# A change to a kernel

A Trainium2 kernel in raw Bass. Each change is traced through the code before it is run; then its result is given, and at the end why.

## The inputs

From the reference program:

~~~python
D_MODEL = 1024
BATCH = 1
SEQ = 512
DEPTH = 1
N_META = 16
HEAD_DIM = 64
SWA_Q_HEADS = D_MODEL // (2 * HEAD_DIM)
SWA_KV_HEADS = max(SWA_Q_HEADS // 4, 1)
SWA_GROUP = SWA_Q_HEADS // SWA_KV_HEADS
FOX_HEADS = D_MODEL // (2 * HEAD_DIM)
SWA_Q_W = SWA_Q_HEADS * HEAD_DIM
SWA_KV_W = SWA_KV_HEADS * HEAD_DIM
FOX_W = FOX_HEADS * HEAD_DIM
D_MIX = SWA_Q_W + FOX_W
OFF_QA = SWA_Q_W
OFF_KA = OFF_QA + SWA_KV_W
OFF_VA = OFF_KA + SWA_KV_W
OFF_QB = OFF_VA + FOX_W
OFF_KB = OFF_QB + FOX_W
OFF_VB = OFF_KB + FOX_W
D_PROJ = OFF_VB + FOX_HEADS
WINDOW = 128
BLOCK = 128
N_BUCKETS = 32
MAX_DISTANCE = 128
D_FF = -(-8 * D_MODEL // (3 * 256)) * 256
EPS = 1e-6
NEG_INF = -1e30
DEPTH_2 = 2
CONF_WIDTH = 512
CONF_KERNEL = 31
SC_WIDTH = 512
SC_KERNEL = 3
MLA_HEADS = 8
QK_NOPE = 64
QK_ROPE = 32
V_HEAD = 64
Q_LORA = 384
KV_LORA = 256
MLA_WIDTH = MLA_HEADS * V_HEAD
ROPE_THETA = 10000.0
Q_BLOCK = 128
N_BRANCH = 3
LN_EPS = 1e-5
RMS_EPS = 1e-6
ADA_SCALE = 0.5
def setup_inputs(seed=0):
    out = dict(first_inputs(seed))
    for name, value in second_inputs(seed + 1).items():
        if name != "x":
            out[name + "_2"] = value
    return out
def setup_inputs(seed=0):
    import zlib
    import numpy as np
    out = dict(_drawn_inputs(seed))
    spreads = {}
    factors = {'sinks': 8.0,
     'b_ada_2': 4.742,
     'conv_a_w_2': 3.335,
     'conv_a_b_2': 8.0,
     'ln_a_g_2': 8.0,
     'ln_a_b_2': 8.0,
     'w_a_out_2': 3.112,
     'q_norm_g_2': 8.0,
     'kv_norm_g_2': 8.0,
     'w_uq_2': 8.0,
     'w_ukv_2': 5.327,
     'w_c_out_2': 5.282}
    for name, (base, spread) in spreads.items():
        noise = np.random.default_rng([zlib.crc32(name.encode()), seed]).standard_normal(out[name].shape)
        drawn = base * np.exp(spread * noise) if base else spread * noise
        out[name] = __import__('jax').numpy.asarray(drawn.astype(out[name].dtype))
    for name, factor in factors.items():
        out[name] = (out[name] * factor).astype(out[name].dtype)
    return out
~~~

## The kernel

This version passes the check below. Parts that the changes do not touch are left out, as marked.

~~~python
import math
from contextlib import ExitStack
import numpy as np
import concourse.bass as bass
from concourse import mybir
ALU = mybir.AluOpType
ACT = mybir.ActivationFunctionType
AX = mybir.AxisListType
F32 = mybir.dt.float32
F32R = mybir.dt.float32r
I32 = mybir.dt.int32
P = 128
# ... lines 13 to 15 left out
KD = D // P
# ... lines 17 to 19 left out
KF = FF // P
# ... lines 21 to 23 left out
KC = CA // P
# ... lines 25 to 35 left out
L_BANK1 = 3 + 2 + 4 + 4 + 6
L_LAT, L_CG, L_UQ, L_UKV, L_A, L_B, L_M, L_WO = 0, 3, 5, 7, 8, 14, 22, 40
SLOTS2 = 44
N_SLOTS = SLOTS1 + LAYERS * SLOTS2
ROW_W, ROW_M = 384, 272
ROW = ROW_W + ROW_M
V_BADA, V_CAW = 0, 24
V_CAB = V_CAW + KC * TAPS
V_LAG, V_LAB = V_CAB + KC, V_CAB + 2 * KC
V_CBW = V_LAB + KC
V_QG = V_CBW + KC * CB
V_KG = V_QG + 3
V_LG, V_LB = V_KG + 2, V_KG + 2 + KD
NV2 = V_LB + KD
def tri(b):
    return b * (b + 1) // 2
class Tally:
    def __init__(self, base=0):
        self.base, self.n = base, 0
    def add(self, k=1):
        self.n += k
    def val(self, extra=0):
        return self.base + (self.n + extra)
class Fills:
    def __init__(self, base0=0, base1=0):
        self.f = [Tally(base0), Tally(base1)]
    def take(self, b):
        self.f[b].add()
        return self.f[b].val()
class Chain:
    def __init__(self, eng, sem, base=0):
        self.eng, self.sem, self.base, self.n = eng, sem, base, 0
    def mark(self, ins):
        ins.then_inc(self.sem, 1)
        self.n += 1
        return self.n
    def need(self, mark):
        self.eng.wait_ge(self.sem, self.base + mark)
    def link(self, ins):
        self.need(self.mark(ins))
TF1, TF2 = 3 + NB + 1 + 3 + 6 + 6 + KF + 2 * KD - 1, 68
FILL1 = (5 + 3 + 4 + 4 + KF + 1, 4 + 3 + 4 + 4 + KF + 1)
FILL2 = 56
EARLY = KD // 2
SQ1, SQ2 = 5 * KD, 5 + 2 * KC + EARLY + KD
SPREADS1 = 5
SQUARES2 = 5 + KC + KD + 2
# ... lines 83 to 88 stand in the diff
S_Q2, S_QA, S_OF, S_OW = 6, 7, 9, 11
Q2_TILES, QA_TILES, OF_TILES = 2, 4, 8
DENSE_STEPS = KD * (Q2_TILES + QA_TILES) + 4 * OF_TILES
FIRST_STEPS = 7
def dense_until(j):
    return FIRST_STEPS + -(-(j + 1) * (DENSE_STEPS - FIRST_STEPS) // BATCHES)
def dense_step(i):
    n1 = KD * (Q2_TILES + QA_TILES)
    if i < n1:
        t = i // KD
        return t, i % KD, KD, S_Q2 + t // 2, t % 2
    t = (i - n1) // 4
    return Q2_TILES + QA_TILES + t, (i - n1) % 4, 4, S_OF + t // 4, t % 4
def tiles_ended(j):
    return [dense_step(i)[0] for i in range(dense_until(j - 1), dense_until(j))
            if dense_step(i)[1] == dense_step(i)[2] - 1]
SPLITS = {j0 + k: (g, k) for j0, g in ((2, 8), (9, 9), (15, 10), (22, 11), (27, 12)) for k in range(4)}
def batch_head(j):
    return 2 * (j // 4) + j % 2
def batch_blocks(j):
    first = j // 2 % 2 == 0
    if j < FOX_BATCHES:
        return (0, 3) if first else (1, 2)
    return (0, 1) if first else (2, 3)
def batch_keys(j, b):
    return NM + P * (b + 1 if j < FOX_BATCHES else min(b, 1) + 1)
def batch_columns(j):
    first, second = batch_blocks(j)
    n1, n2 = batch_keys(j, first), batch_keys(j, second)
    c2 = T - NM if j < FOX_BATCHES and second == 3 else T
    return ((first, n1, 0, 0), (second, n2, c2, n1))
def batch_turned(j):
    first, second = batch_blocks(j)
    if j >= FOX_BATCHES:
        return ((0, 0), (1, 0), (1, 1)) if second == 1 else ((2, 1), (2, 2), (3, 2), (3, 3))
    if second == 3:
        return ((0, 0), (3, 0), (3, 1), (3, 2), (3, 3))
    return ((1, 0), (2, 0), (1, 1), (2, 1), (2, 2))
def program(nc, a, out):
    ctx = ExitStack()
    with ctx:
        base = (nc.sbuf_base + 31) // 32 * 32
        at = [base]
        def sb_at(name, shape, dt, offset):
            assert offset + 4 * int(np.prod(shape[1:])) <= nc.sbuf_usable_end // 32 * 32, name
            return nc.alloc_sbuf_tensor_at(name, shape, dt, offset=offset)
        def sb(name, shape, dt=F32, offset=None):
# ... lines 136 to 167 left out
        sq = sb("sq", [P, 2, T])
        acc = sb("acc", [P, T])
        R = sb("R", [P, T])
# ... lines 171 to 257 left out
        sig = sq[:, 0, :]
# ... lines 259 to 282 left out
        ps = ctx.enter_context(nc.psum_tensor("ps", [P, 8 * T], F32))
        def bank(b, n=T, p0=0, p1=P, c0=0):
# ... lines 285 to 302 left out
        bank_read = [sem("bank_read0"), sem("bank_read1")]
        sq_ready = sem("sq_ready")
        sq_added = sem("sq_added")
        sum_full = sem("sum_full")
        diag_done = sem("diag_done")
        r_spread = sem("r_spread")
        mean_added = sem("mean_added")
        mean_full = sem("mean_full")
# ... lines 311 to 316 left out
        rt_done = sem("rt_done")
# ... lines 318 to 389 left out
        h_scaled = sem("h_scaled")
# ... lines 391 to 410 left out
        def _(pool):
# ... lines 412 to 424 left out
            def add_up(n, norm, tiles):
                if not (isinstance(norm, int) and norm == 0):
                    pool.wait_ge(consts_in, 16 * N_CONST)
                    pool.wait_ge(sum_full, norm)
# ... lines 429 to 431 left out
                nc.gpsimd.tensor_tensor(acc[:, :], first, second, ALU.add).then_inc(sq_added, 2)
                for j, (src, ready, count) in enumerate(tiles[2:]):
                    pool.wait_ge(ready, count)
                    pool.wait_ge(sq_added, n + (j + 2))
                    nc.gpsimd.tensor_tensor(acc[:, :], acc[:, :], src, ALU.add).then_inc(sq_added, 1)
            def squares(k0, n, ready):
                return [(sq[:, (k0 + j) % 2, :], sq_ready, ready + (j + 1)) for j in range(n)]
# ... lines 439 to 465 left out
            for L in range(LAYERS):
                n, norm = SQ1 + SQ2 * L, NORM1 + NORM2 * L
                nsq = SQ1 + SQUARES2 * L
# ... lines 469 to 472 left out
                pool.wait_ge(sq_added, n + 5)
# ... lines 474 to 479 left out
                add_up(n + (5 + 2 * KC), norm + 4,
                       [(h[:, j, :], bank_read[j % 2], FILL1[j % 2] + FILL2 * L + (FILL2 - 5 + j // 2 + 1))
                        for j in range(EARLY)])
                add_up(n + (5 + 2 * KC + EARLY), norm + 5, squares(0, KD - 2, nsq + (5 + KC)))
                pool.wait_ge(sum_full, norm + 7)
                pool.sem_inc(sq_added, 2)
        @block.tensor
        def _(pe):
# ... lines 488 to 516 left out
            def sums(norm, n_added):
                pe.wait_ge(sq_added, n_added)
                if not (isinstance(norm, int) and norm == 0):
                    pe.wait_ge(rt_done, norm)
                nc.tensor.matmul(bank(B_ST), ones[:, :], acc[:, :], start=True, stop=True).then_inc(sum_full, 1)
            def token_sums(norm, n_added, late, b):
                pe.wait_ge(sq_added, n_added)
                if norm:
                    pe.wait_ge(rt_done, norm)
                for t in range(NB):
                    last = nc.tensor.matmul(bank(b, 1, c0=t), acc[:, t * P:(t + 1) * P], ones[:, 0:1], start=t == 0,
                                            stop=not late and t == NB - 1)
                for i in late:
                    pe.wait_ge(sq_ready, KD * norm + i + 1)
                    for t in range(NB):
                        last = nc.tensor.matmul(bank(b, 1, c0=t), sq[:, i % 2, t * P:(t + 1) * P], ones[:, 0:1],
                                                start=False, stop=i == KD - 1 and t == NB - 1)
                last.then_inc(sum_full, 1)
# ... lines 535 to 840 left out
                            if q == 0 and kk == 0:
                                down_bank(j)
                            last = product(kk, j)
                    last.then_inc(slot_done, 1)
                else:
                    pe.wait_ge(al_done, 2 * q + 2)
                    for c in range(2):
                        cs = slice(HC * c, HC * (c + 1))
                        for j in range(KD):
                            if c == 1:
                                if j == 3:
                                    down_sums(0, 0)
                                if j == 5:
                                    down_spread(0, 0)
                                pe.wait_ge((even_y, odd_y)[j % 2], j // 2 + 1)
                            for kk in range(2):
                                r = 2 * (q % 2) + kk
                                whi, wlo = w(g, kk * D + j * P)
                                last = mm3(bank(j, HC), whi, wlo, act_h[:, r, cs], act_l[:, r, cs],
                                           c == 1 and kk == 0, kk == 1)
                            last.then_inc(slot_done if c == 1 and j == KD - 1 else tile_full, 1)
            def down_sums(c, b):
                n = KD * (3 + c)
                pe.wait_ge(sq_added, n + (KD - 2))
                pe.wait_ge(rt_done, 3 + c)
                pe.wait_ge(bank_read[c], FILL1[c])
                for i, src in enumerate((acc[:, :], sq[:, 0, :], sq[:, 1, :])):
                    if i:
                        pe.wait_ge(sq_ready, n + (KD - 2 + i))
                    for t in range(2):
                        last = nc.tensor.matmul(bank(b, 1, c0=t), src[:, HC * c + t * P:HC * c + (t + 1) * P],
                                                ones[:, 0:1], start=i == 0 and t == 0, stop=i == 2 and t == 1)
                last.then_inc(sum_full, 1)
            def down_spread(c, b):
                pe.wait_ge(diag_done, 4 + c)
                for t in range(2):
                    last = nc.tensor.matmul(bank(b, P, c0=P * t), ones[:, :], tmp[:, 1, HC * c + t * P:HC * c + (t + 1) * P],
                                            start=True, stop=True)
                last.then_inc(r_spread, 1)
            pe.wait_ge(rt_done, 3)
            for q in range(KF // 2):
                down_slot(q)
            for b in range(2):
                fills.take(b)
            assert (fills.f[0].n, fills.f[1].n) == FILL1, (fills.f[0].n, fills.f[1].n)
            def block_sums(b, src, c, start, stop=False):
                for t in range(2):
# ... lines 888 to 909 stand in the diff
                    for t in range(2):
                        last = nc.tensor.matmul(bank(B_O + c, P, c0=HC * i + P * t), ones[:, :],
                                                tmp[:, i, HC * c + t * P:HC * c + (t + 1) * P], start=True, stop=True)
                last.then_inc(r_spread, 1)
            for L in range(LAYERS):
                fills = Fills(FILL1[0] + FILL2 * L, FILL1[1] + FILL2 * L)
                G = SLOTS1 + SLOTS2 * L
                nsum = NORM1 + NORM2 * L
                nadd = SQ1 + SQ2 * L
                split0 = SP1 - KD + SP2 * L
                for b in range(2):
                    fills.take(b)
                split_ready(G)
                if L == 0:
                    pe.wait_ge(late_y, 4)
                for c in range(2):
                    cs = slice(HC * c, HC * (c + 1))
                    for k in range(KD):
                        if c == 0 and k == 3:
                            if L:
# ... lines 930 to 936 stand in the diff
                                down_spread(1, 1)
                        pe.wait_ge(x_lo, 2 * KD * L + (KD * c + k + 1))
                        for i in range(4):
                            if c == 0 and i == 2:
                                split_ready(G + 1, k // 2)
                            whi, wlo = w(G + i // 2, k * 2 * P + i % 2 * P)
                            last = mm3(bank(2 + i, HC, c0=HC * c), whi, wlo, Xh[:, k, cs], Xl[:, k, cs],
                                       k == 0, k == KD - 1)
                            if c == 1 and k == KD - 1:
                                last.then_inc(tile_full if i % 2 == 0 else slot_done, 1)
                split_ready(G + 2)
                for j in range(2):
                    fills.f[j].add(2)
                    for k in range(KD):
                        whi, wlo = w(G + 2, k * 2 * P + j * P)
                        last = mm3(bank(LAT_BANK[4 + j]), whi, wlo, Xh[:, k, :], Xl[:, k, :], k == 0, k == KD - 1)
                    last.then_inc(tile_full if j == 0 else slot_done, 1)
                    if j == 0:
                        sums(nsum, nadd + 3)
                pair_slot(G + L_CG, fills)
                sums(nsum + 1, nadd + 5)
                pair_slot(G + (L_CG + 1), fills)
                for s in range(2):
                    g = G + (L_UQ + s)
                    split_ready(g)
                    if s == 0:
                        pe.wait_ge(lo_done, split0 + (KD + 3))
                    for j in range(4):
                        wait_fill(fills, j % 2, 0 if s == 0 and j < 2 else 1)
                        for k in range(3):
                            whi, wlo = w(g, k * 4 * P + j * P)
                            last = mm3(bank(j), whi, wlo, lat_h[:, k, :], lat_l[:, k, :], k == 0, k == 2)
                        last.then_inc(slot_done if j == 3 else tile_full, 1)
                g = G + L_UKV
                split_ready(g)
                pe.wait_ge(lo_done, split0 + (KD + 5))
                for j in range(4):
                    wait_fill(fills, j % 2, 0 if j < 2 else 1)
                    for k in range(2):
                        whi, wlo = w(g, k * 4 * P + j * P)
                        last = mm3(bank(j), whi, wlo, lat_h[:, 3 + k, :], lat_l[:, 3 + k, :], k == 0, k == 1)
                    last.then_inc(tile_full, 1)
                for t in range(NB):
                    wait_fill(fills, t % 2, 1)
                    for k in range(2):
                        whi, wlo = w(g, D + k * T, T)
                        last = mm3(bank(VC_BANK[t]), lat_h[:, 3 + k, t * P:(t + 1) * P], lat_l[:, 3 + k, t * P:(t + 1) * P],
# ... lines 984 to 1013 left out
                        for k in range(b + 1):
                            for e in range(2):
                                last = nc.tensor.matmul(bank(B_O, P, DH * e, DH * (e + 1), c0=P * b),
                                                        Vc[:, k, DH * (hd - 1 + e):DH * (hd + e)],
                                                        PTc[e][:, P * (tri(b) + k):P * (tri(b) + k + 1)],
                                                        start=k == 0, stop=k == b)
                    last.then_inc(pv2_done, 1)
                for s in range(L_A + HEADS, L_M):
                    pair_slot(G + s, fills)
                def y_slot(s, yh, yl, ready, follows=False):
                    split_ready(G + s)
                    for j in range(4):
                        wait_fill(fills, j % 2, 1 if follows or j >= 2 else 0)
                        for k in range(KC):
                            if j == 0:
                                pe.wait_ge(lo_done, split0 + (ready - KC + 1 + k))
                            whi, wlo = w(G + s, k * 4 * P + j * P)
                            last = mm3(bank(j), whi, wlo, yh[:, k, :], yl[:, k, :], k == 0, k == KC - 1)
                        last.then_inc(slot_done if j == 3 else tile_full, 1)
                for br, (yh, yl) in enumerate(((yc_h, yc_l), (yb_h, yb_l))):
                    for half in range(2):
                        s = L_M + 6 * br + 3 * half
                        pair_slot(G + s, fills)
                        pair_slot(G + (s + 1), fills)
                        y_slot(s + 2, yh, yl, KD + 5 + KC * (br + 1))
                for s in range(4):
                    pair_slot(G + (L_M + 12 + s), fills)
                    if s < 2:
                        sums(nsum + (2 + s), nadd + (5 + KC * (s + 1)))
                for s in range(2):
                    y_slot(L_M + 16 + s, ya_h, ya_l, KD + 5 + 3 * KC, s == 1)
                for s in range(4):
                    g = G + (L_WO + s)
                    split_ready(g)
                    if s == 3:
                        continue
                    for j in range(2):
                        wait_fill(fills, j)
                        for k in range(KD):
                            if s == 0 and j == 0:
                                pe.wait_ge(lo_done, split0 + (KD + 5 + 3 * KC + k + 1))
                            if 2 * s + j == EARLY and k == KD - 1:
                                sums(nsum + 4, nadd + (5 + 2 * KC + EARLY))
                            whi, wlo = w(g, k * 2 * P + j * P)
                            last = mm3(bank(j), whi, wlo, Xh[:, k, :], Xl[:, k, :], k == 0, k == KD - 1)
                        last.then_inc(tile_full if j == 0 else slot_done, 1)
                for c in range(2):
                    cs = slice(HC * c, HC * (c + 1))
# ... lines 1062 to 1070 stand in the diff
                        last.then_inc(slot_done if c == 1 and j == 1 else tile_full, 1)
                if L + 1 == LAYERS:
                    half_sums(L, 1)
                    half_spread(L, 1)
                assert fills.f[0].n == FILL2 and fills.f[1].n == FILL2, (fills.f[0].n, fills.f[1].n)
        @block.scalar
        def _(sc):
            def act_(o_, i_, f, **kw):
                return nc.scalar.activation(o_, i_, f, **kw)
            def slot_hi(g, part=None):
                if g >= N_SLOTS:
                    return
                sc.wait_ge(w_landed[g % NBUF], 16 * (g // NBUF + 1))
                if g >= NBUF:
                    sc.wait_ge(slot_done, g - NBUF + 1)
                c = slice(0, SLOT) if part is None else slice(part * SLOT // 4, (part + 1) * SLOT // 4)
                last = act_(w_hi[:, g % NBUF, c], w_raw[:, g % NBUF, c], ACT.Copy)
                last.then_inc(w_hi_done, 4 if part is None else 1)
            def square(src, n, k, width=D):
                if not (isinstance(n, int) and n < 2):
                    sc.wait_ge(sq_added, n - 1)
                act_(sq[:, k % 2, :], src, ACT.Square, scale=width ** -0.5).then_inc(sq_ready, 1)
            def root(norm, e=0):
                sc.wait_ge(sum_full, norm + 1)
                act_(R[:, :], bank(B_ST), ACT.Sqrt, bias=eps[:, e:e + 1]).then_inc(rt_done, 1)
            def hi(dst, n, k, src=None):
                sc.wait_ge(t_ready, n + 1)
                act_(dst, tmp[:, k % 2, :] if src is None else src, ACT.Copy).then_inc(hi_done, 1)
            def full(tf, g, last):
                if last:
                    sc.wait_ge(slot_done, g + 1)
                else:
                    tf.add()
                    sc.wait_ge(tile_full, tf.val())
            tf = Tally()
            sc.dma_start(metaT[:, :, :], a["metaT"]).then_inc(meta_in, 16)
            sc.dma_start(wf[:, :, :], a["wf"]).then_inc(meta_in, 16)
            sc.dma_start(tab[0:32, :], a["rel_bias"]).then_inc(tables_in, 16)
            sc.dma_start(tab[32:33, :], a["outside"]).then_inc(tables_in, 16)
            sc.dma_start(onehot[:, :], a["onehot"]).then_inc(tables_in, 16)
            def bias_row(hd):
                sc.wait_ge(brow_full, hd + 1)
                act_(brow[:, hd, 0:ROW_W], bank(4, ROW_W), ACT.Copy)
                act_(brow[:, hd, ROW_W:ROW], bank(5, ROW_M), ACT.Copy).then_inc(brow_done, 1)
            def token_root(norm, b):
                sc.wait_ge(sum_full, norm + 1)
                act_(rs[:, :], bank(b, NB), ACT.Sqrt, bias=eps[:, 0:1]).then_inc(rt_done, 1)
            sc.wait_ge(init_done, 1)
# ... lines 1119 to 1181 left out
            act_(rope_q[:, :], sq[:, 0, :], ACT.Sin).then_inc(rope_done, 1)
# ... lines 1183 to 1251 left out
            for s in range(S_OW, S_GU):
                for j in range(4):
                    full(tf, s, j == 3)
                    n = 4 * (s - S_OW) + j
                    sc.wait_ge(bank_read[j % 2], FILL1[j % 2] - KF - 4 + n // 2)
# ... lines 1257 to 1270 left out
            act_(R[:, :], bank(B_O), ACT.Copy).then_inc(r_copied, 1)
# ... lines 1272 to 1278 left out
            f0, f1 = FILL1[0] - KF, FILL1[1] - KF
            for t in range(KF):
                if t:
                    slot_hi(S_GU + t + 2)
                sc.wait_ge(bank_read[0], f0 + t)
                sc.wait_ge(bank_read[1], f1 - 2 + t)
                act_(sgate[:, t % 2, :], tmp[:, t % 2, :], ACT.Silu).then_inc(sgate_done, 1)
                if t >= KF - 2:
                    down_hi(t - (KF - 2))
            tf.add(KF)
            sc.wait_ge(bank_read[1], FILL1[1] - 1)
            for q in range(1, KF // 2):
                slot_hi(S_DOWN + q + 1)
                if q > 1:
                    down_hi(q)
            act_(warm[:, :], eps[:, 0:1], ACT.Sqrt)
            def down_square(j, c):
                cs = slice(HC * c, HC * (c + 1))
                if c == 0:
                    full(tf, SLOTS1 - 1, False)
                    src = bank(j, HC)
                else:
                    if j < 2:
                        sc.wait_ge(bank_read[j], FILL1[j])
                    else:
                        sc.wait_ge(late_y, j - 1)
                    src = y[:, j, cs]
                if j > 1:
                    sc.wait_ge(sq_added, KD * (3 + c) + j - 1)
                act_(sq[:, j % 2, cs], src, ACT.Square, scale=D ** -0.5).then_inc(sq_ready, 1)
            def down_y(j):
                act_(y[:, j, :], bank(j), ACT.Copy).then_inc(even_y, 1)
            def down_root(c, b):
                sc.wait_ge(sum_full, 4 + c)
                act_(rs[:, 2 * c:2 * c + 2], bank(b, 2), ACT.Sqrt, bias=eps[:, 0:1]).then_inc(rt_done, 1)
            def down_x(j, c):
                cs = slice(HC * c, HC * (c + 1))
                sc.wait_ge(x_norm, KD * c + j + 1)
                for dst in (Xf, Xh):
                    last = act_(dst[:, j, cs], h[:, j, cs], ACT.Identity, scale=ada[:, 8 + j:9 + j], bias=ada[:, j:j + 1])
                last.then_inc(x_hi, 1)
            for j in range(KD):
                down_square(j, 0)
                if j % 2 == 0:
                    down_y(j)
            tf.add(KD - 1)
            for j in range(3):
                down_square(j, 1)
# ... lines 1327 to 1339 stand in the diff
            slot_hi(SLOTS1 + 1, 3)
            down_x(4, 0)
            down_root(1, 1)
            for j in range(5, KD):
                down_x(j, 0)
            for j in range(KD):
                down_x(j, 1)
            assert tf.n == TF1, tf.n
            for L in range(LAYERS):
                G = SLOTS1 + SLOTS2 * L
                tf = Tally(TF1 + TF2 * L)
                split0 = SP1 - KD + SP2 * L
                nsum = NORM1 + NORM2 * L
                nadd = SQ1 + SQ2 * L
                b1 = FILL1[1] + FILL2 * L
                def next_hi(s):
                    slot_hi(G + s)
                next_hi(2)
                for k in range(5):
                    if k == 4:
                        next_hi(L_CG)
                        next_hi(L_CG + 1)
                    full(tf, G + k // 2, k % 2 == 1)
                    square(bank(LAT_BANK[k]), nadd + k, k, 3 * P if k < 3 else 2 * P)
                    act_(lat[:, k, :], bank(LAT_BANK[k]), ACT.Copy).then_inc(bank_read[k % 2], 1)
                root(nsum)
                full(tf, G + L_CG, False)
                act_(cg[:, 0, :], bank(0), ACT.Silu).then_inc(bank_read[0], 1)
                next_hi(L_UQ)
                for j in range(3):
                    hi(lat_h[:, j, :], split0 + (KD + j), KD + j)
                sc.wait_ge(kpe_done, L + 1)
                act_(krope[96:P, 0, :], krope[64:96, 0, :], ACT.Copy).then_inc(kpe_both, 1)
                full(tf, G + L_CG, True)
                act_(cg[:, 1, :], bank(1), ACT.Silu).then_inc(bank_read[1], 1)
                root(nsum + 1)
                for j in range(3, 5):
                    hi(lat_h[:, j, :], split0 + (KD + j), KD + j)
                for j in range(2):
                    full(tf, G + (L_CG + 1), j == 1)
                    act_(cg[:, 2 + j, :], bank(j), ACT.Silu).then_inc(bank_read[j], 1)
                for s in range(2):
                    next_hi(L_UQ + s + 1)
                    tf.add(3)
                next_hi(L_UKV + 1)
                for j in range(4):
                    full(tf, G + L_UKV, False)
# ... lines 1387 to 1452 left out
                for s in range(4):
# ... lines 1454 to 1457 left out
                    if s == 0:
                        for t in range(KC):
                            sc.wait_ge(zc_ready, (KC + EARLY) * L + (t + 1))
# ... lines 1461 to 1479 left out
                done = [FILL1[b] + FILL2 * (L + 1) for b in range(2)]
                nq = nadd + (5 + 2 * KC + EARLY)
                def centred_square(j):
                    if j < EARLY:
                        sc.wait_ge(zc_ready, (KC + EARLY) * L + (KC + j + 1))
# ... lines 1485 to 1487 left out
                def half_square(j, c):
                    cs = slice(HC * c, HC * (c + 1))
                    sc.wait_ge(bank_read[j % 2], done[j % 2] - 1 + c)
                    sc.wait_ge(sq_added, nq + (j - 1))
                    act_(sq[:, j % 2, cs], h[:, j, cs], ACT.Square, scale=D ** -0.5).then_inc(sq_ready, 1)
                def half_root(c):
                    sc.wait_ge(var_done, 2 * L + c + 1)
                    act_(rs[:, 2 * c:2 * c + 2], var[:, 2 * c:2 * c + 2], ACT.Sqrt, bias=eps[:, 1:2]).then_inc(rt_done, 1)
# ... lines 1496 to 1532 left out
        def _(ve):
# ... lines 1534 to 1551 left out
            def split(items, n0, k0):
                for i, (pre, _, _) in enumerate(items):
                    if not (isinstance(n0, int) and n0 + i < 2):
                        ve.wait_ge(lo_done, n0 + (i - 1))
                    pre(tmp[:, (k0 + i) % 2, :]).then_inc(t_ready, 1)
                    if i:
                        rest(n0 + (i - 1), k0 + i - 1, items[i - 1][1], items[i - 1][2])
                rest(n0 + (len(items) - 1), k0 + len(items) - 1, items[-1][1], items[-1][2])
            def split_input(pre, n0):
                for j in range(KD):
                    pre(Xf[:, j, :], j).then_inc(t_ready, 1)
                    if j:
                        rest(n0 + (j - 1), 0, Xh[:, j - 1, :], Xl[:, j - 1, :], src=Xf[:, j - 1, :])
                rest(n0 + (KD - 1), 0, Xh[:, KD - 1, :], Xl[:, KD - 1, :], src=Xf[:, KD - 1, :])
            def inv_root(norm):
                ve.wait_ge(rt_done, norm + 1)
                own.link(nc.vector.reciprocal(R[:, :], R[:, :]))
# ... lines 1569 to 1580 left out
            def token_roots(norm):
                ve.wait_ge(rt_done, norm + 1)
# ... lines 1583 to 1586 left out
            for j in range(1, KD):
                ve.wait_ge(sq_ready, j + 1)
                if j == 1:
                    tt(acc[:, :], sq[:, 0, :], sq[:, 1, :], ALU.add).then_inc(sq_added, 2)
# ... lines 1591 to 1593 left out
                else:
                    ve.wait_ge(sq_added, j)
                    tt(acc[:, :], acc[:, :], sq[:, j % 2, :], ALU.add).then_inc(sq_added, 1)
# ... lines 1597 to 1643 left out
            ang, cnt = sq[:, 0, :], sq[:, 1, :]
            ve.wait_ge(pos_in, 16)
            own.link(nc.vector.tensor_copy(R[:, :], pos[:, :]))
            own.link(ts(ang, R[:, :], ropec[:, 0:1], None, ALU.mult))
# ... lines 1648 to 1717 left out
            def add_y_square(j):
                ve.wait_ge(sq_ready, KD + j + 1)
                if j == 1:
                    ve.wait_ge(sum_full, 1)
                    tt(acc[:, :], sq[:, 0, :], sq[:, 1, :], ALU.add).then_inc(sq_added, 2)
                else:
                    ve.wait_ge(sq_added, KD + j)
                    tt(acc[:, :], acc[:, :], sq[:, j % 2, :], ALU.add).then_inc(sq_added, 1)
# ... lines 1726 to 1741 left out
            def add_square(j):
                ve.wait_ge(sq_ready, 2 * KD + j + 1)
                if j == 1:
                    tt(acc[:, :], sq[:, 0, :], sq[:, 1, :], ALU.add).then_inc(sq_added, 2)
                elif j > 1:
                    ve.wait_ge(sq_added, 2 * KD + j)
                    tt(acc[:, :], acc[:, :], sq[:, j % 2, :], ALU.add).then_inc(sq_added, 1)
            token_roots(1)
            ve.sem_inc(sq_added, 1)
# ... lines 1751 to 1777 left out
            for t in range(KF):
                full(tf, S_GU + t, False)
                b = 2 * (t % 2)
                tt(tmp[:, t % 2, :], bank(b), R[:, :], ALU.mult).then_inc(bank_read[0], 1)
# ... lines 1782 to 1784 left out
                own.link(tt(sgate[:, t % 2, :], sgate[:, t % 2, :], R[:, :], ALU.mult))
# ... lines 1786 to 1813 left out
                ve.wait_ge(x_hi, n + 1)
                tt(Xl[:, j, cs], Xf[:, j, cs], Xh[:, j, cs], ALU.subtract).then_inc(x_lo, 1)
            def down_add(j, c):
                cs, n = slice(HC * c, HC * (c + 1)), KD * (3 + c)
                ve.wait_ge(sq_ready, n + j + 1)
                if j == 1:
                    tt(acc[:, cs], sq[:, 0, cs], sq[:, 1, cs], ALU.add).then_inc(sq_added, 2)
                else:
                    ve.wait_ge(sq_added, n + j)
                    tt(acc[:, cs], acc[:, cs], sq[:, j % 2, cs], ALU.add
                       ).then_inc(sq_added, 3 if c == 0 and j == KD - 3 else 1)
            def odd_copy(j):
                ve.wait_ge(sq_ready, KD * 3 + j + 1)
                nc.vector.tensor_copy(y[:, j, :], bank(j)).then_inc(odd_y, 1)
            def second_half(j):
                full(tf, SLOTS1 - 1, j == KD - 1)
                if j % 2 == 0:
                    ve.wait_ge(even_y, j // 2 + 1)
                cs = slice(HC, T)
                tt(y[:, j, cs], bank(j, HC), y[:, j, cs], ALU.add).then_inc(bank_read[j] if j < 2 else late_y, 1)
            def down_roots(c):
                two = slice(2 * c, 2 * c + 2)
                ve.wait_ge(rt_done, 4 + c)
                own.link(nc.vector.reciprocal(ri[:, two], rs[:, two]))
                for t in range(2 * c, 2 * c + 2):
                    last = ts(tmp[:, 1, t * P:(t + 1) * P], ident[:, :], ri[:, t:t + 1], None, ALU.mult)
                last.then_inc(diag_done, 1)
            def down_x(j, c):
                cs = slice(HC * c, HC * (c + 1))
                if j == 0:
                    ve.wait_ge(r_spread, 4 + c)
                if c == 0 and j % 2 == 0:
                    ve.wait_ge(even_y, j // 2 + 1)
                own.link(stt(tmp[:, j % 2, cs], y[:, j, cs], vec1[:, 3 * KD + j:3 * KD + j + 1], bank(c, HC), ALU.mult, ALU.mult))
                tt(h[:, j, cs], h[:, j, cs], tmp[:, j % 2, cs], ALU.add).then_inc(x_norm, 1)
                if j or c:
                    i, d = (j - 1, c) if j else (KD - 1, 0)
                    x_rest(KD * d + i, i, slice(HC * d, HC * (d + 1)))
            for j in range(1, KD):
                if j < KD - 2:
                    down_add(j, 0)
                if j % 2:
                    odd_copy(j)
            second_half(0)
            second_half(1)
            second_half(2)
            down_add(1, 1)
# ... lines 1861 to 1878 stand in the diff
            slot_lo(SLOTS1 + 1, 3)
            down_x(5, 0)
            down_roots(1)
            ve.sem_inc(sq_added, 2)
            for j in range(6, KD):
                down_x(j, 0)
            for j in range(KD):
                down_x(j, 1)
            x_rest(2 * KD - 1, KD - 1, slice(HC, T))
            assert own.n == OWN1, ('own1', own.n)
            assert tf.n == TF1, tf.n
            for L in range(LAYERS):
                own = Chain(ve, dve_own, OWN1 + OWN2 * L)
                tf = Tally(TF1 + TF2 * L)
                G = SLOTS1 + SLOTS2 * L
                split0 = SP1 - KD + SP2 * L
                nsum = NORM1 + NORM2 * L
                bf = Fills(FILL1[0] + FILL2 * L, FILL1[1] + FILL2 * L)
                def next_lo(s):
                    slot_lo(G + s)
                def ada_col(c):
                    return ada[:, bass.ds(24 * L + c, 1)]
                for s in range(1, 3):
                    next_lo(s + 1)
                tf.add(3)
                ve.wait_ge(slot_done, G + 3)
                tt(krope[64:96, 0, :], bank(B_O, T, 64, 96), rope_q[64:96, :], ALU.mult)
                tt(krope[64:96, 1, :], bank(B_O, T, 96, P), rope_q[96:P, :], ALU.mult).then_inc(bank_read[1], 1)
                bf.f[0].add(3)
                bf.f[1].add(3)
                ve.wait_ge(bank_read[1], bf.f[1].val())
                own.link(tt(krope[64:96, 0, :], krope[64:96, 0, :], krope[64:96, 1, :], ALU.add))
                ts(krope[64:96, 0, :], krope[64:96, 0, :], -MLA_SCALE, None, ALU.mult).then_inc(kpe_done, 1)
                def latents(norm, j0, j1, g0):
                    inv_root(norm)
                    split([((lambda o_, j=j: stt(o_, lat[:, j, :], vec(L, g0 + j - j0), R[:, :], ALU.mult, ALU.mult)),
                            lat_h[:, j, :], lat_l[:, j, :]) for j in range(j0, j1)], split0 + (KD + j0), KD + j0)
                next_lo(L_CG + 1)
                latents(nsum, 0, 3, V_QG)
                next_lo(L_UQ)
                latents(nsum + 1, 3, 5, V_KG)
                tf.add(2)
                bf.f[0].add(2)
                bf.f[1].add(2)
                for s in range(2):
                    next_lo(L_UQ + s + 1)
                    for j in range(4):
# ... lines 1926 to 2057 left out
                for s in range(4):
# ... lines 2059 to 2063 left out
                    if s == 0:
                        ve.wait_ge(sum_full, nsum + 3)
# ... lines 2066 to 2068 left out
                        ve.wait_ge(zc_ready, (KC + EARLY) * L + KC)
                        ve.sem_inc(rt_done, 1)
                    if s == 1:
                        inv_root(nsum + 3)
                        next_lo(L_M + 15)
                        for t in range(KC):
                            tt(cacc[:, t, :], cacc[:, t, :], R[:, :], ALU.mult).then_inc(ln_mid, 1)
# ... lines 2076 to 2085 left out
                for s in range(4):
                    next_lo(L_WO + s + 1)
                    for j in range(2):
# ... lines 2089 to 2091 left out
                        if jj == EARLY:
                            ve.wait_ge(sum_full, nsum + 5)
                            for t in range(KD):
                                ins = stt(h[:, t, :], bank(B_ST), -1.0 / (EARLY * P), h[:, t, :], ALU.mult, ALU.add)
                                if t < EARLY:
                                    ins.then_inc(zc_ready, 1)
                            own.link(ins)
                            ve.sem_inc(rt_done, 1)
# ... lines 2100 to 2104 left out
                        if jj == EARLY + 1:
                            for b in range(2):
                                ve.wait_ge(bank_read[b], bf.f[b].val())
                            tt(R[:, :], h[:, jj - 1, :], h[:, jj, :], ALU.add).then_inc(mean_added, 1)
# ... lines 2109 to 2119 left out
                def half_mean(c):
                    two = slice(2 * c, 2 * c + 2)
                    mean_bank, var_bank = (3, 4) if c == 0 else (0, 1)
                    ve.wait_ge(mean_full, 2 * L + c + 1)
                    own.link(ts(delta[:, two], bank(mean_bank, 2), 1.0 / D, None, ALU.mult))
                    half_diag(0, c, delta)
                    own.link(tt(var[:, two], delta[:, two], delta[:, two], ALU.mult))
                    ve.wait_ge(sum_full, nsum + 6 + c)
                    tt(var[:, two], bank(var_bank, 2), var[:, two], ALU.subtract).then_inc(var_done, 1)
                def half_root(c):
                    two = slice(2 * c, 2 * c + 2)
                    ve.wait_ge(rt_done, nsum + 6 + c)
# ... lines 2132 to 2174 left out
                assert bf.f[0].n == FILL2 and bf.f[1].n == FILL2, (bf.f[0].n, bf.f[1].n)
# ... lines 2176 to 2317 left out
~~~

## The check

Each version is built for the chip and then run in the instruction-level simulator with its race detector on. The run must end, and the outputs must be finite and agree with the reference within bounds. A version can fail by a data race, a semaphore race, a deadlock, NaN or inf, wrong values, a read of memory that it has not written, or a refusal by the build. The simulator fills memory that was never written with NaN and refuses most reads of bytes that still belong to an earlier tile.

## Change 1, to the kernel above

~~~diff
--- before.py
+++ after.py
@@ -83,6 +83,7 @@
 NORM1, NORM2 = 5, 7
 SP1, SP2 = 2 * KD, 5 + 3 * KC + KD
 HC = T // 2
+SUM_STEPS = (1, 2, 4, 5, 6, 7)
 OWN1, OWN2 = 135, 199
 BATCHES = 2 * HEADS * 2
 FOX_BATCHES = BATCHES // 2
@@ -888,22 +889,29 @@
                     last = nc.tensor.matmul(bank(b, 1, c0=t), src[:, HC * c + t * P:HC * c + (t + 1) * P], ones[:, 0:1],
                                             start=start and t == 0, stop=stop and t == 1)
                 return last
+            def half_sum(L, c, i):
+                mean_bank, var_bank = (3, 4) if c == 0 else (0, 1)
+                if i == 0:
+                    pe.wait_ge(mean_added, L + 1)
+                    for b in range(2):
+                        pe.wait_ge(bank_read[b], FILL1[b] + FILL2 * (L + 1) - 2 + c)
+                    block_sums(mean_bank, R, c, True)
+                if i in (1, 2):
+                    pe.wait_ge(bank_read[i - 1], FILL1[i - 1] + FILL2 * (L + 1) - 1 + c)
+                    last = block_sums(mean_bank, h[:, KD - 3 + i, :], c, False, i == 2)
+                    if i == 2:
+                        last.then_inc(mean_full, 1)
+                if i in (3, 4):
+                    pe.wait_ge(sq_ready, SQ1 + SQUARES2 * (L + 1) - 6 + 2 * c + i)
+                    block_sums(var_bank, sq[:, i - 3, :], c, i == 3)
+                if i == 5:
+                    if c == 0:
+                        pe.wait_ge(sq_added, SQ1 + SQ2 * L + (5 + 2 * KC + EARLY + KD - 2))
+                        pe.wait_ge(rt_done, NORM1 + NORM2 * L + 5)
+                    block_sums(var_bank, acc, c, False, True).then_inc(sum_full, 1)
             def half_sums(L, c):
-                n0, n1 = (FILL1[b] + FILL2 * (L + 1) - 1 + c for b in range(2))
-                mean_bank, var_bank = (3, 4) if c == 0 else (0, 1)
-                pe.wait_ge(mean_added, L + 1)
-                pe.wait_ge(bank_read[0], n0)
-                pe.wait_ge(bank_read[1], n1)
-                block_sums(mean_bank, R, c, True)
-                block_sums(mean_bank, h[:, KD - 2, :], c, False)
-                block_sums(mean_bank, h[:, KD - 1, :], c, False, True).then_inc(mean_full, 1)
-                if c == 0:
-                    pe.wait_ge(sq_added, SQ1 + SQ2 * L + (5 + 2 * KC + EARLY + KD - 2))
-                    pe.wait_ge(rt_done, NORM1 + NORM2 * L + 5)
-                block_sums(var_bank, acc, c, True)
-                pe.wait_ge(sq_ready, SQ1 + SQUARES2 * (L + 1) - 2 + 2 * c)
-                block_sums(var_bank, sq[:, 0, :], c, False)
-                block_sums(var_bank, sq[:, 1, :], c, False, True).then_inc(sum_full, 1)
+                for i in range(6):
+                    half_sum(L, c, i)
             def half_spread(L, c):
                 pe.wait_ge(diag_done, SPREADS1 + 4 * L + 2 * c + 2)
                 for i in range(2):
@@ -930,7 +938,7 @@
                                 half_sums(L - 1, 1)
                             else:
                                 down_sums(1, 1)
-                        if c == 0 and k == KD - 1:
+                        if c == 0 and k == KD - 3:
                             if L:
                                 half_spread(L - 1, 1)
                             else:
@@ -1062,9 +1070,9 @@
                     for j in range(2):
                         wait_fill(fills, j)
                         for k in range(KD):
-                            if c == 1 and j == 0 and k == 5:
-                                half_sums(L, 0)
-                            if c == 1 and j == 1 and k == 3:
+                            if c == 1 and j == 0 and k in SUM_STEPS:
+                                half_sum(L, 0, SUM_STEPS.index(k))
+                            if c == 1 and j == 1 and k == 4:
                                 half_spread(L, 0)
                             whi, wlo = w(g, k * 2 * P + j * P)
                             last = mm3(bank(j, HC, c0=HC * c), whi, wlo, Xh[:, k, cs], Xl[:, k, cs], k == 0, k == KD - 1)
@@ -1327,13 +1335,12 @@
             down_root(0, 0)
             slot_hi(SLOTS1 + 1, 0)
             down_square(3, 1)
+            down_x(0, 0)
             down_square(4, 1)
             slot_hi(SLOTS1 + 1, 1)
-            down_square(5, 1)
-            down_x(0, 0)
-            down_square(6, 1)
             down_x(1, 0)
-            down_square(7, 1)
+            for j in range(5, KD):
+                down_square(j, 1)
             slot_hi(SLOTS1 + 1, 2)
             down_x(2, 0)
             down_x(3, 0)
@@ -1861,18 +1868,18 @@
             down_roots(0)
             second_half(3)
             slot_lo(SLOTS1 + 1, 0)
+            down_x(0, 0)
             down_add(2, 1)
             second_half(4)
+            second_half(5)
+            down_x(1, 0)
             down_add(3, 1)
-            second_half(5)
-            down_x(0, 0)
-            down_add(4, 1)
             second_half(6)
             slot_lo(SLOTS1 + 1, 1)
-            down_x(1, 0)
-            down_add(5, 1)
+            down_add(4, 1)
             second_half(7)
             down_x(2, 0)
+            down_add(5, 1)
             slot_lo(SLOTS1 + 1, 2)
             down_x(3, 0)
             down_x(4, 0)
~~~

### Trace

1. The hunks.
- Adds `SUM_STEPS`.
- Splits PE `half_sums` into six `half_sum` steps: banks 3/4 (c=0) and 0/1 (c=1); `R`, `h`, `sq`, `acc`; new waits on `bank_read` and `sq_ready`. The variance order becomes sq0, sq1, acc.
- Moves `down_spread(1, 1)` from k=7 to k=5: `diag_done`, `r_spread`, bank 1.
- Spreads the c=0 steps over k in `SUM_STEPS`; `half_spread(L, 0)` moves from k=3 to k=4.
- - ScalarE: `down_x(0,0)` moves ahead of squares 4..7 and `down_x(1,0)` ahead of squares 5..7.
- VectorE: `down_x`, `down_add` and `second_half` are reordered.

2. `mean_added` and `R`. Step i=0 keeps `wait_ge(mean_added, L + 1)` before reading `R`. VectorE raises it at `jj == EARLY + 1` = 5, a tile PE issued before the c loop. No cycle arises.

3. `bank_read` counts. Let done = FILL1[b] + FILL2(L+1). `half_square` waits for `done - 1 + c`, so the c=0 halves bring the count to done-1 and the c=1 halves to done. Tiles 4 and 5 bring it to done-2.
- i=0 waits for done-2+c, one less than before. Are the banks free? For c=1 the mean bank is 0, and done-1 covers the read of its c=0 columns. The c=1 read of bank 0 is covered only by done.
- For c=0 the banks are 3 and 4, which these counts reach through tiles 4 and 5.

4. c=1, i=0 writes `bank(0, 1, c0=t)` with start at t=0, after waiting only for done-1 on both counters. With LAYERS as last layer, `half_sums(L, 1)` follows the c=1 matmuls directly. The printed diff line shows those matmuls write `bank(j, HC, c0=HC * c)`, which is bank 0, columns 256..511, for j=0. A reader of that half, in lines left out after 2089, raises `bank_read[0]` to done.
- The old code waited n0 = done before any write to bank 0. The new i=0 waits done-1, which `wait_fill(fills, j)` at c=1 has plausibly already required.
- So the PE write to bank 0, columns 0..1, is not ordered against the evacuation read of bank 0, columns 256..511.
- `mean_added` was raised before either half and adds no order. The wait for done comes only at i=1, after the write.
- The Trainium skill, "PSUM — Partial Sum Buffer", says two engines on one bank × quadrant collide even at disjoint columns. All 128 partitions are involved here.
- Timing: the j=0 read starts after `tile_full`, while PE runs 8 × mm3 for j=1. It probably ends first, but no semaphore forces that.

5. Does step 3's count hold? The assert gives `fills.f[b].n == FILL2` after the c loop, with one `wait_fill` per c and j. The last fill of bank 0 is c=1, and its read makes done. The Pool check agrees: tile j is ready at FILL2-5+j//2+1, so tiles 0/1 give done-4, 2/3 give done-3, 4/5 give done-2, and the halves give done-1 and done. The count stands, and so does the gap in step 4. The accumulation itself is unharmed, since the bank 0 group has ended and a start clears bits, not data.

6. `h` reads at i=1, 2. `h[:, KD-3+i]` is h[:,6] after `bank_read[0]` ≥ done-1+c, and h[:,7] after `bank_read[1]` ≥ done-1+c. Each matches its writer. For c=0 these fall at k=2 and k=4 of the c=1, j=0 tile. The reads they wait on depend on c=0 `tile_full`, already issued. Interleaving with bank 0 accumulation touches other banks.

7. `sq_ready` at i=3, 4. With E = SQ1 + SQUARES2(L+1), i=3 waits E-3+2c and i=4 waits E-2+2c. The old single wait was E-2+2c. The four half squares end at E-3, E-2, E-1 and E, so sq0 is covered if `half_square(6,c)` precedes `half_square(7,c)`. That order lies in left-out lines 1496 to 1532.

8. The variance bank's first write is now i=3, ahead of the `sq_added` and `rt_done` waits.
- For c=1, bank 1 is covered by `bank_read[1]` ≥ done at i=2.
- For c=0, bank 4 is written before `rt_done` ≥ norm+5. That increment follows VectorE's read of `bank(B_ST)` at jj=EARLY. `mean_added` comes later on the same engine, after `own.link(ins)`, so i=0 already covers it.
- `acc` is read at i=5 behind `sq_added`. `half_square` waits `sq_added` ≥ nq+j-1, which Pool gives without these sums. `sum_full` still rises on the last matmul, and matmuls complete in program order.

9. `down_spread(1,1)` at k=5. It waits `diag_done` ≥ 5 from VectorE `down_roots(1)`.
- That follows `down_x(5,0)`, whose `x_rest(4)` needs `x_hi` ≥ 5 from ScalarE `down_x(4,0)`. It also needs `rt_done` 5 from `down_root(1,1)`, which needs `down_sums(1,1)` at k=3.
- Before the spread PE needs `x_lo` up to 5, given inside `down_x(5,0)`, which precedes `down_roots(1)`.
- `slot_hi` and `slot_lo` parts 0..2 come earlier as well, so no cycle exists.
- Bank 1 was last read by `down_root(1,1)`, ordered through `rt_done` and `diag_done`. The read of `tmp[:,1,HC:]` is followed by `down_x(1,1)`, behind the `r_spread` 5 wait.

10. `half_spread(L,0)` at k=4 is later than before, and its wait is unchanged.

11. The ScalarE and VectorE interleave.
- ScalarE order: sq3, x0, sq4, x1, sq5, sq6, sq7, x2. VectorE order: sh3, x0, add2, sh4, sh5, x1, add3, sh6, add4, sh7, x2, add5.
- sq3 needs `late_y` 2 (sh3) and `sq_added` n+2 (add1). VectorE x0 needs `r_spread` 4, from PE at j=5 after `down_roots(0)`. PE's `odd_y` and `even_y` waits are met earlier.
- ScalarE x0 follows `x_norm` 1. sq4 needs sh4 and add2. VectorE x1 waits `x_hi` 1 and raises `x_norm` 2 first. add3 needs sq3.
- sq5 needs sh5 and add3. add4 needs sq4. sq6 needs sh6 and add4. sq7 needs sh7 and add5.
- VectorE x2 precedes add5, and its `x_rest(1)` needs `x_hi` 2 from ScalarE x1, which precedes sq5. add5 needs sq5. Every wait is met.

12. Counts and data. The number of `own.link` and `full` calls is unchanged, so the asserts hold. `late_y` still rises in order 2..7. `down_x` c=0 reads bank 0 after the spread, and `down_sums(0,0)` wrote bank 0 behind `bank_read[0]` ≥ FILL1[0]. `down_sums(1,1)` needs `sq_added` n+6 (add5) and squares 6 and 7, none of which depends on PE beyond k=2.

13. Forecast. No deadlock or wrong value appears in steps 6 to 12. The one fault is step 4: the i=0 matmul into bank 0 for c=1 lost its wait for done. It is unordered on every schedule against the evacuation read of that bank's second half. The bytes are disjoint, so the failure is a bank conflict. A data race is expected.

Verdict before the run: it fails with a data race (chance of passing: 24 in 100).

### Result

The version failed with a data race.

~~~text
PsumBankConflict: PSUM bank conflict (core 0): PE WRITE(ps) and the earlier DVE READ(ps) both use PSUM bank 0, partitions 0-31, and nothing orders them: the earlier instruction is DVE instruction #1768 and engine PE is only synchronized with DVE instructions through #1767.
Prior Instruction I-15007 : DVE TensorScalarPtr wait:S[h_scaled]>=15 out=[dt.float32@h_49_set+3328:[[4096, 128], [1, 256]]] in=[dt.float32@ps_set+256:[[4096, 128], [1, 256]], dt.float32@ada_65_set+46:[[48, 128], [1, 1]], dt.float32@h_49_set+3328:[[4096, 128], [1, 256]]] op0=AluOpType.mult reverse0=False op1=AluOpType.add reverse1=False apply_transpose=False is_tensor_scalar_addr=False is_scalar_tensor_tensor=True is_tensor_tensor_scan=False negate_second_output=False  update:S[bank_read0]++1
Current Instruction I-9591 :  PE Matmult wait:S[bank_read1]>=149 out=[dt.float32@ps_set:[[4096, 128], [1, 1]]] in=[dt.float32@ones_60_set:[[128, 128], [1, 1]], dt.float32@R_71_set+256:[[512, 128], [1, 128]]] start_tensor_calc=True stop_tensor_calc=False tile_size=(128, 128) tile_position=(0, 0) 
~~~

## Trying a fix

Step 4 found it. The wait `bank_read1 >= 149` is `FILL1[1] + FILL2 * 2 - 1` for L=1, c=1. The PE write is the bank 0 mean sum over `R+256`. DVE #1768 reads `ps+256` for `h+3328`, tile 6's second half, and raises `bank_read0` to done.

~~~diff
--- before.py
+++ after.py
@@ -895,5 +895,5 @@
                     pe.wait_ge(mean_added, L + 1)
                     for b in range(2):
-                        pe.wait_ge(bank_read[b], FILL1[b] + FILL2 * (L + 1) - 2 + c)
+                        pe.wait_ge(bank_read[b], FILL1[b] + FILL2 * (L + 1) - 2 + 2 * c)
                     block_sums(mean_bank, R, c, True)
                 if i in (1, 2):
~~~

For c=1 the first step now waits for done on both counters, as the old `half_sums` did, so DVE #1768 is ordered before the bank 0 write. No deadlock should follow, since both reads depend only on matmuls already issued. For c=0 the wait stays at done-2 and the spread-out steps are kept. The remaining risk is a hidden fault on bank 3 or 4, or in the left-out order around the earlier `half_spread`. Chance of passing: 86 in 100.

The patched version passed the check.

The run confirms the lost bank 0 wait as the fault. At L=1, c=1 the patch makes the first step wait for 151 and 150, and it leaves c=0 alone, so it cures the fault and keeps the spread steps. The wait on `bank_read[1]` comes before bank 1's first write needs it, as in the old code. The forecast's "depend only on matmuls already issued" is too strong: the message's read also waits for `h_scaled`. The pass settles nothing about the chip.

## Why change 1 failed

The rule is in the message and in the Trainium skill, "PSUM — Partial Sum Buffer": two engines on one bank × quadrant must be ordered even at disjoint columns. Before the change, `half_sums` waited for `n0` = 39 + 112 = 151 ahead of its first write to bank 0, and I-15007 is the read that brings `bank_read0` to that count.

On a chip (not run) an overlap would raise `PSUM_COLLISION`, and the colliding read could put wrong values into `h`. Only the j=1 tile's matmuls and the `half_spread(L, 0)` among them, with its `diag_done` wait, separate the two accesses.

The trace in hindsight. Step 4 decided it, naming the i=0 write to bank 0 for c=1 and the lost wait; step 5 supported the count. Step 4 took the reader from left-out lines; the message settles it as VectorE's I-15007. Step 5 extended the Pool formula past `range(EARLY)` to tiles 4/5 and the halves; the runs agree, since a wait for 150 left the read unordered and a wait for 151 ordered it and was met. Step 7 rested on the left-out order of `half_square`, and step 8 on the unprinted value of `B_ST`. The patched version differs from the failing one in the i=0 wait alone, so neither raised a fault in the simulator. Steps 1 and 9 name only `down_spread(1, 1)`, but the same hunk also moves `half_spread(L - 1, 1)` from k=7 to k=5; the trace did not follow that call, and the patched version passed with it moved.

To carry over. When a block of PSUM matmuls is split into steps and its waits are spread among them, check for each value of the loop parameter that the first write into each bank still waits for the count of that bank's last reader, even where the columns are disjoint.
